# A change to a kernel

A Trainium2 kernel in Tile. Each change is traced through the code before it is run; then its result is given, and at the end why.

## The inputs

From the reference program:

~~~python
D_MODEL = 2048
BATCH = 1
SEQ = 256
DEPTH = 1
HEAD_DIM_A = 64
HQ_A = 16
HKV_A = 4
GQA_GROUP = HQ_A // HKV_A
WINDOW = 128
ROPE_THETA = 10000.0
H_B = 4
DK_B = D_MODEL // 2 // H_B
DV_B = D_MODEL // H_B
GK_RANK = 16
GK_NORMALIZER = 16.0
CHUNK = 64
D_FF = ((8 * D_MODEL // 3 + 255) // 256) * 256
CONV_WIDTH = 3
EPS = 1e-6
Q_A = HQ_A * HEAD_DIM_A
KV_A = HKV_A * HEAD_DIM_A
QK_B = H_B * DK_B
V_B = H_B * DV_B
SPLIT_SIZES = (Q_A, KV_A, KV_A, QK_B, QK_B, V_B, GK_RANK, V_B, D_MODEL, D_MODEL)
IN_COLS = sum(SPLIT_SIZES)
kernel_name = "hybrid_swa_gla_convffn_block"
_drawn_inputs = setup_inputs
def setup_inputs(seed: int = 0) -> dict:
    key = jax.random.key(seed)
    ks = jax.random.split(key, 24)
    def nrm(k, shape, scale):
        return jax.random.normal(k, shape, jnp.float32) * scale
    L, D = DEPTH, D_MODEL
    return {
        "x": nrm(ks[0], (BATCH, SEQ, D), 1.0),
        "c": nrm(ks[1], (BATCH, D), 1.0),
        "positions": jnp.broadcast_to(jnp.arange(SEQ, dtype=jnp.int32), (BATCH, SEQ)),
        "w_mod": nrm(ks[2], (L, D, 6 * D), 0.5 * D ** -0.5),
        "b_mod": nrm(ks[3], (L, 6 * D), 0.02),
        "mix_norm_pre": 1.0 + nrm(ks[4], (L, D), 0.02),
        "mix_norm_post": 1.0 + nrm(ks[5], (L, D), 0.02),
        "w_in": nrm(ks[6], (L, D, IN_COLS), D ** -0.5),
        "attn_sinks": nrm(ks[7], (L, HQ_A), 0.5),
        "w_gk_up": nrm(ks[8], (L, GK_RANK, QK_B), GK_RANK ** -0.5),
        "b_gk": nrm(ks[9], (L, QK_B), 0.1),
        "gla_norm": 1.0 + nrm(ks[10], (L, DV_B), 0.02),
        "w_branch_attn": nrm(ks[11], (L, Q_A, D), Q_A ** -0.5),
        "w_branch_gla": nrm(ks[12], (L, V_B, D), V_B ** -0.5),
        "w_out": nrm(ks[13], (L, D, D), D ** -0.5),
        "ffn_norm_pre": 1.0 + nrm(ks[14], (L, D), 0.02),
        "ffn_norm_post": 1.0 + nrm(ks[15], (L, D), 0.02),
        "w_up": nrm(ks[16], (L, D, 2 * D_FF), D ** -0.5),
        "conv_w": nrm(ks[17], (L, CONV_WIDTH, 2 * D_FF), CONV_WIDTH ** -0.5),
        "conv_b": nrm(ks[18], (L, 2 * D_FF), 0.02),
        "w_down": nrm(ks[19], (L, D_FF, D), D_FF ** -0.5),
    }
def setup_inputs(seed=0):
    import zlib
    import numpy as np
    out = dict(_drawn_inputs(seed))
    spreads = {}
    factors = {'mix_norm_pre': 5.344,
     'mix_norm_post': 8.0,
     'attn_sinks': 200.0,
     'b_gk': 4.575,
     'gla_norm': 8.0,
     'ffn_norm_pre': 20.514,
     'ffn_norm_post': 93.373,
     'conv_b': 22.205}
    for name, (base, spread) in spreads.items():
        noise = np.random.default_rng([zlib.crc32(name.encode()), seed]).standard_normal(out[name].shape)
        drawn = base * np.exp(spread * noise) if base else spread * noise
        out[name] = jnp.asarray(drawn.astype(out[name].dtype))
    for name, factor in factors.items():
        out[name] = (out[name] * factor).astype(out[name].dtype)
    return out
~~~

## The kernel

This version passes the check below. Parts that the changes do not touch are left out, as marked.

~~~python
from contextlib import ExitStack
import numpy as np
import concourse.bass as bass
import concourse.tile as tile
from concourse import mybir
from concourse._compat import with_exitstack
F32 = mybir.dt.float32
F32R = mybir.dt.float32r
I32 = mybir.dt.int32
AF = mybir.ActivationFunctionType
ALU = mybir.AluOpType
AX = mybir.AxisListType
ET = mybir.EngineType
P = 128
D = 2048
KC = D // P
TOK = 256
EPS = 1e-6
NFF = 44
NG = 22
HW = 1024
C_ID, C_INV, C_MASK, C_SCAN = 0, 128, 160, 416
C_END = 672
V_BMOD, V_PRE1, V_POST1, V_PRE2, V_POST2, V_BGK, V_SINK = 0, 96, 112, 128, 144, 160, 168
V_END = 184
W_GN, W_CW, W_CB = 0, 512, 512 + 264
W_END = 512 + 352
@with_exitstack
def block_kernel(ctx: ExitStack, tc: tile.TileContext, x, cvec, pos, idn, cst, vec, vec2, gmask,
# ... lines 30 to 32 left out
    const = ctx.enter_context(tc.tile_pool(name="const", bufs=1))
    big = ctx.enter_context(tc.tile_pool(name="big", bufs=1))
    rawp = ctx.enter_context(tc.tile_pool(name="rawp", bufs=6))
    hip = ctx.enter_context(tc.tile_pool(name="hip", bufs=3))
    lop = ctx.enter_context(tc.tile_pool(name="lop", bufs=3))
    tmp = ctx.enter_context(tc.tile_pool(name="tmp", bufs=6))
    sgp = ctx.enter_context(tc.tile_pool(name="sgp", bufs=3))
    vbp = ctx.enter_context(tc.tile_pool(name="vbp", bufs=2))
    sm = ctx.enter_context(tc.tile_pool(name="sm", bufs=4))
    psp = ctx.enter_context(tc.tile_pool(name="psp", bufs=1, space=bass.MemoryType.PSUM))
    def bank(i):
        return psp.tile([P, 512], F32, name=f"ps{i}", tag=f"b{i}")
    def region(tag, shape, name, dt=F32):
        return big.tile(shape, dt, name=name, tag=tag)
    def t2k():
        return tmp.tile([P, 512], F32, name="t2k", tag="t2k")
    def small(n, tag):
        return sm.tile([P, n], F32, name=tag, tag=tag)
    S = {}
    ident = const.tile([P, P], F32, name="ident")
    nc.sync.dma_start(out=ident, in_=idn)
    ccol = const.tile([P, KC], F32, name="ccol")
# ... lines 55 to 59 left out
    vc = const.tile([P, V_END], F32, name="vc")
    nc.sync.dma_start(out=vc, in_=vec)
    posi = const.tile([P, 2], I32, name="posi")
    cs = const.tile([P, C_END - P], F32, name="cs")
    vc2 = const.tile([P, W_END], F32, name="vc2")
    gm = const.tile([P, P], I32, name="gm")
    sqj = const.tile([P, 512], mybir.dt.bfloat16, name="sqj")
    def late_consts():
        nc.sync.dma_start(out=vc2[:, W_CW:], in_=vec2[:, W_CW:])
        nc.sync.dma_start(out=cs, in_=cst[:, P:])
        nc.sync.dma_start(out=gm, in_=gmask)
        nc.sync.dma_start(out=posi, in_=pos)
    def cc(o, n):
        return cs[:, o - P:o - P + n]
    onec = const.tile([P, 1], F32, name="onec")
    nc.gpsimd.memset(onec, 1.0)
    modc = const.tile([P, 96], F32, name="modc")
    acol = const.tile([P, 32], F32, name="acol")
    gcol = const.tile([P, 32], F32, name="gcol")
    mhalf = const.tile([P, 4], F32, name="mhalf")
    nc.gpsimd.memset(mhalf, -0.5)
    hx = region("H", [P, KC, 2, TOK], "h", F32R)
    h_hi, h_lo = hx[:, :, 0], hx[:, :, 1]
    def rstd_of(ss, n, denom):
        ms = small(n, f"ms{n}")
        nc.vector.tensor_scalar(out=ms, in0=ss, scalar1=1.0 / denom, scalar2=EPS, op0=ALU.mult, op1=ALU.add)
        rs = small(n, f"rs{n}")
        nc.gpsimd.tensor_tensor(rs, ms, mhalf[:, :n], op=ALU.pow)
        return rs
    def diag_of(rs):
        dg = sgp.tile([P, P], F32, name="diag", tag="diag", bufs=2)
        nc.vector.tensor_scalar(out=dg, in0=ident, scalar1=rs, scalar2=None, op0=ALU.mult)
        return dg
# ... lines 93 to 100 left out
        def c_diag(n):
            dg = t2k()
            for j in range(4):
                nc.vector.tensor_scalar(out=dg[:, j * P:(j + 1) * P], in0=ident, scalar1=ccol[:, 4 * n + j:4 * n + j + 1],
                                        scalar2=None, op0=ALU.mult)
            ps = bank(n)
            nc.tensor.matmul(out=ps, lhsT=ones[:, :P], rhs=dg, start=True, stop=True)
            return ps
        def c_copy(n, ps):
            nc.scalar.copy(cact[:, n * 512:(n + 1) * 512], ps)
        def sums(t):
            ssx = small(2, "ssx")
            nc.vector.scalar_tensor_tensor(out=junk[:, t, :HW], in0=xh[:, t, :HW], scalar=1.0, in1=xh[:, t, :HW],
                                           op0=ALU.mult, op1=ALU.mult, accum_out=ssx[:, 0:1])
            nc.scalar.activation(junk[:, t, HW:], xh[:, t, HW:], AF.Square, accum_out=ssx[:, 1:2])
            return ssx
        def scale(ssx):
            ssy = small(1, "ssy")
            nc.vector.tensor_tensor(ssy, ssx[:, 0:1], ssx[:, 1:2], op=ALU.add)
            return diag_of(rstd_of(ssy, 1, float(D)))
# ... lines 121 to 139 left out
    items = []
    def mod_item(idx, post=None):
        items.append(dict(kind="mod", src=wM[idx], n=D, idx=idx, post=post))
    def bias_item(c):
        items.append(dict(kind="bias", src=wS[c], n=D, c=c))
    def w_item(src, n, mm, side=1, hold=None):
        items.append(dict(kind="w", src=src, n=n, mm=mm, side=side, hold=hold))
    def mod_proc(it, half, raw):
# ... lines 148 to 159 left out
    def bias_proc(it, half, raw):
        c = it["c"]
        sh = modc[:, c:c + 1]
        if c == 0 and half == 0:
            S["E"] = region("E", [P, 2, D], "bias_v")
        acc = S["E"][:, 0, half * HW:(half + 1) * HW]
        if c == 0:
            nc.vector.tensor_scalar(out=acc, in0=raw, scalar1=sh, scalar2=None, op0=ALU.mult)
        else:
            nc.vector.scalar_tensor_tensor(out=acc, in0=raw, scalar=sh, in1=acc, op0=ALU.mult, op1=ALU.add)
        if c == KC - 1 and half:
            side.append(bias_side())
    def load(it, half):
        w = min(it["n"], HW)
        raw = rawp.tile([P, HW], F32, name="raw", tag="raw")
        it["raw", half] = raw[:, :w]
        nc.sync.dma_start(out=raw[:, :w], in_=it["src"][:, half * HW:half * HW + w])
    def prep(it, half):
        raw = it.pop(("raw", half))
# ... lines 179 to 187 left out
        else:
            hi = hip.tile([P, HW], F32R, name="hi", tag="hi")
            lo = lop.tile([P, HW], F32R, name="lo", tag="lo")
# ... lines 191 to 196 left out
    side = []
    at_bufs = []
    def side_step(n=1):
        for _ in range(n):
            while side:
                try:
                    next(side[0])
                    break
                except StopIteration:
                    side.pop(0)
    def mm3(o, lh, ll, rh, rl, start, stop):
        nc.tensor.matmul(out=o, lhsT=lh, rhs=rh, start=start, stop=False)
        nc.tensor.matmul(out=o, lhsT=lh, rhs=rl, start=False, stop=False)
        nc.tensor.matmul(out=o, lhsT=ll, rhs=rh, start=False, stop=stop)
    def split_to(hi_ap, lo_ap, src_ap):
        nc.scalar.copy(hi_ap, src_ap)
        nc.vector.tensor_tensor(lo_ap, src_ap, hi_ap.bitcast(F32), op=ALU.subtract)
    def outer_mm(c, n_all, x_of, evac, split=False, mid=None):
        def one(c, t, n, hi, lo):
            xh_, xl_ = x_of()
            i = 4 * t + n
            if c == 0:
                S["acc", i] = bank(i)
            ns = slice((n % 2) * 512, (n % 2 + 1) * 512)
            ts = slice(t * P, (t + 1) * P)
            mm3(S["acc", i], xh_(c)[:, ts], xl_(c)[:, ts], hi[:, ns], lo[:, ns], c == 0, c == n_all - 1)
            if c == n_all - 1:
                evac(t, n, S["acc", i])
        def go(it, half, hi, lo):
            if not split or c < n_all - 3:
                for n in (2 * half, 2 * half + 1):
                    for t in range(2):
                        one(c, t, n, hi, lo)
                return
            for n in (2 * half, 2 * half + 1):
                one(c, 0, n, hi, lo)
            S["held", c, half] = (hi, lo)
            if c == n_all - 1 and half == 1:
                cs_ = range(n_all - 3, n_all)
                for c_, n in [(c_, n) for c_ in cs_ for n in range(4)] if mid else [(c_, n) for n in range(4) for c_ in cs_]:
                    if n == 2 and c_ == n_all - 1 and mid:
                        mid()
                    one(c_, 1, n, *S["held", c_, n // 2])
        return go
    def half_mm(bi, half, hi, lo, x2, nk):
        if half == 0:
            S["hb"] = bank(bi)
        ps = S["hb"]
        for j in range(8):
            c = half * 8 + j
            fs = slice(j * P, (j + 1) * P)
            a = (ps, hi[:, fs], x2[:, c].rearrange("p s t -> p (s t)"))
            b = (ps[:, :TOK], lo[:, fs], x2[:, c, 0])
            for o, w, m in ((a, b) if c < nk - 1 else (b, a)):
                nc.tensor.matmul(out=o, lhsT=w, rhs=m, start=c == 0 and o is ps, stop=c == nk - 1 and o is ps)
        return ps if (half + 1) * 8 == nk else None
    def halves(o, ps, scale=1.0):
        nc.scalar.activation(o, ps[:, TOK:], AF.Copy, scale=scale)
        nc.vector.scalar_tensor_tensor(out=o, in0=ps[:, :TOK], scalar=scale, in1=o, op0=ALU.mult, op1=ALU.add)
        return o
    def make_h1(c):
        def go():
            a = acol[:, c:c + 1]
            nc.vector.scalar_tensor_tensor(out=a, in0=modc[:, 16 + c:17 + c], scalar=1.0,
                                           in1=vc[:, V_PRE1 + c:V_PRE1 + c + 1], op0=ALU.add, op1=ALU.mult)
            nc.scalar.activation(h_hi[:, c], xnT[:, c], AF.Copy, scale=a)
            nc.vector.scalar_tensor_tensor(out=h_lo[:, c], in0=xnT[:, c], scalar=a, in1=h_hi[:, c].bitcast(F32),
                                           op0=ALU.mult, op1=ALU.subtract)
        return go
    def make_h2(c):
        def go():
            ht = t2k()[:, :TOK]
            nc.scalar.activation(ht, xnT[:, c], AF.Identity, scale=acol[:, c:c + 1], bias=modc[:, c:c + 1])
            split_to(h_hi[:, c], h_lo[:, c], ht)
        return go
    def h_of():
        return lambda c: h_hi[:, c], lambda c: h_lo[:, c]
    def evac_1(t, n, ps):
        if t == 0 and n == 0:
            S["C"] = region("C", [P, 4096], "qkv")
            S["qkv"] = S["C"][:, 0:3072].rearrange("p (t n) -> p t n", t=2)
            S["vb", 3] = vbp.tile([P, 2, 512], F32, name="vb", tag="vb")
        dst = S["vb", 3][:, t] if n == 3 else S["qkv"][:, t, n * 512:(n + 1) * 512]
        if t == 0:
            nc.scalar.copy(dst, ps)
        else:
            nc.vector.tensor_copy(dst, ps)
    for c in range(KC):
        mod_item(16 + c, post=make_h1(c))
        w_item(wS[c], D, outer_mm(c, KC, h_of, evac_1), side=0)
    def evac_2(t, n, ps):
        if t == 0 and n == 0:
            S["gs"] = region("A", [P, 2, D], "gs")
        g = S["gs"][:, t, n * 512:(n + 1) * 512]
        nc.scalar.activation(g, ps, AF.Silu)
        nc.vector.tensor_tensor(g, g, vc2[:, W_GN:W_GN + 512], op=ALU.mult)
    for c in range(KC):
        mod_item(c, post=make_h2(c))
        w_item(wOG[c], D, outer_mm(c, KC, h_of, evac_2), side=0)
        if c == 12:
            items[-1]["start"] = lambda: nc.sync.dma_start(out=vc2[:, :W_CW], in_=vec2[:, :W_CW])
    cos2 = const.tile([P, 2, 64], F32, name="cos2")
    sin2 = const.tile([P, 2, 64], F32, name="sin2")
    def rope_tables():
        posf = small(2, "posf")
        nc.vector.tensor_copy(posf, posi)
        tb = t2k()
        ang, kk, r = (tb[:, i * 64:(i + 1) * 64] for i in range(3))
# ... lines 305 to 307 left out
        MAGIC = 12582912.0
# ... lines 309 to 318 left out
        PI = 3.1415925
# ... lines 320 to 327 left out
        nc.vector.tensor_scalar(out=sin2[:, :, 0:32], in0=sin2[:, :, 32:64], scalar1=-1.0, scalar2=None,
                                op0=ALU.mult)
    def gk_mm(it, half, hi, lo):
        ps = bank(0)
        for c in range(KC):
            nc.tensor.matmul(out=ps[:32], lhsT=hi[:, c * 32:(c + 1) * 32], rhs=hx[:, c].rearrange("p s t -> p (s t)"),
                             start=c == 0, stop=c == KC - 1)
        S["bsc"] = bf1[:, 0]
        halves(S["bsc"][:32, 8], ps[:32])
# ... lines 337 to 369 left out
    def qk_mm(f, n):
        def go(it, half, hi, lo):
            if n == 0 and half == 0:
                S["qkb"] = bf1[:, 1]
            ps = half_mm(1 - n % 2, half, hi, lo, hx, KC)
            if ps is None:
                return
            halves(S["qkb"][:, f], ps, 0.0625 if f < 8 else 1.0)
            if n % 4 == 3:
                side.append(gla_scores(n // 4))
        return go
    bias_q = list(range(KC))
    rest = list(range(32, 48)) + list(range(64, 80)) + list(range(48, 64))
    def extra(k=1):
        for _ in range(k):
            if bias_q:
                bias_item(bias_q.pop(0))
            elif rest:
                mod_item(rest.pop(0))
    w_item(wGK, 256, gk_mm, side=0)
# ... lines 390 to 402 left out
    def make_at():
        for i in range(4):
            if i < 2:
                a = S["C"][:, 3072 + 384 * i:3456 + 384 * i].rearrange("p (a b) -> p a b", a=3)
            else:
                a = const.tile([P, 3, P], F32, name=f"at{i}")
            nc.gpsimd.memset(a, 0.0)
            at_bufs.append(a)
# ... lines 411 to 416 left out
        def v4(a):
            return a.rearrange("p (f n c) -> p f n c", f=2, c=64)
        def v3(a):
            return a.rearrange("p (f t) -> p f t", f=2)
# ... lines 421 to 456 left out
        at = at_bufs[h]
# ... lines 458 to 474 left out
    def gla_out(h):
        at = at_bufs[h]
        vb = S["vb", h]
        gs = S["gs"]
        on = []
        ss = small(2, "ssg")
        pss = []
        for t in range(2):
# ... lines 483 to 486 left out
            else:
                nc.tensor.matmul(out=ps, lhsT=at[:, 1], rhs=vb[:, 0], start=True, stop=False)
                nc.tensor.matmul(out=ps, lhsT=at[:, 2], rhs=vb[:, 1], start=False, stop=True)
            o = t2k()
            nc.scalar.activation(o, ps, AF.Square, accum_out=ss[:, t:t + 1])
            on.append(o)
        rs = rstd_of(ss, 2, 512.0)
        for t in range(2):
            nc.vector.scalar_tensor_tensor(out=on[t], in0=pss[t], scalar=rs[:, t:t + 1],
                                           in1=gs[:, t, h * 512:(h + 1) * 512], op0=ALU.mult, op1=ALU.mult)
        yield
        if "ob" not in S:
            S["ob"] = region("BF", [P, 16, 2, TOK], "ob", F32R)
        ob_hi, ob_lo = S["ob"][:, :, 0], S["ob"][:, :, 1]
        for t in range(2):
            pt = bank(6 + t)
            for j in range(4):
                nc.tensor.transpose(pt[:, j * P:(j + 1) * P], on[t][:, j * P:(j + 1) * P], ident)
            split_to(ob_hi[:, 4 * h:4 * h + 4, t * P:(t + 1) * P], ob_lo[:, 4 * h:4 * h + 4, t * P:(t + 1) * P],
                     pt.rearrange("p (j t) -> p j t", t=P))
        S["outs"] = S.get("outs", 0) + 1
        yield
    def drain_outs():
        while S.get("outs", 0) < 4:
            side_step()
    def blk_mm(bi, u):
        def go(it, half, hi, lo):
            if u == 0 and half == 0:
                S["bacc"] = [bank(2 - 2 * (bi % 2)), bank(3 - 2 * (bi % 2))]
            acc = S["bacc"]
            for t in range(2):
                ts = slice(t * P, (t + 1) * P)
                for kk in range(2):
                    c = u * 4 + half * 2 + kk
                    ns = slice(kk * 512, (kk + 1) * 512)
                    mm3(acc[t], h_hi[:, c, ts], h_lo[:, c, ts], hi[:, ns], lo[:, ns], c == 0, c == KC - 1)
            if u < 3 or half == 0:
                return
            if bi == 0:
                v = vbp.tile([P, 2, 512], F32, name="vb", tag="vb")
            else:
                v = S["E"][:, 1, (bi - 1) * 1024:bi * 1024].rearrange("p (t e) -> p t e", t=2)
            S["vb", bi] = v
            for t in range(2):
                nc.scalar.copy(v[:, t], acc[t])
            side.append(gla_out(bi))
            if bi == 2:
                side.append(attn_side())
        return go
    for bi in range(3):
        for u in range(4):
            w_item(wV[bi, u], D, blk_mm(bi, u))
            if u != 1 or bi == 2:
                extra()
    def bias_side():
        on = t2k()[:, :P]
        nc.gpsimd.memset(on, 1.0)
        onr = sgp.tile([P, P], F32R, name="ones", tag="diag", bufs=2)
        nc.scalar.copy(onr, on)
        for pair in ((3, 0), (1, 2)):
            parts = []
            for n in pair:
                hl = [tmp.tile([P, 512], F32R, name="bias_s", tag="t2k") for _ in range(2)]
                split_to(hl[0], hl[1], S["E"][:, 0, n * 512:(n + 1) * 512])
                parts.append(hl)
            yield
            for n, hl in zip(pair, parts):
                ps = bank(4 + n)
                for i in range(2):
                    nc.tensor.matmul(out=ps, lhsT=onr, rhs=hl[i], start=i == 0, stop=i == 1)
                for t in range(2):
                    dst = S["vb", 3][:, t] if n == 3 else S["qkv"][:, t, n * 512:(n + 1) * 512]
                    nc.vector.tensor_tensor(dst, ps, dst, op=ALU.add)
        yield
        yield from gla_out(3)
    def attn_side():
        qkv = S["qkv"]
        S["E2"] = region("E", [P, 4096], "tT")
        tT = S["E2"][:, 0:2560].rearrange("p (c t) -> p c t", t=TOK)
        oa = region("A", [P, 8, 2, TOK], "oa", F32R)
        oa_hi, oa_lo = oa[:, :, 0], oa[:, :, 1]
        S["oa"] = oa
        amask = cc(C_MASK, 256)
        for t in range(2):
            for n in range(3):
                w = 512 if n < 2 else 256
                nh = w // 64
                rw = qkv[:, t, n * 512:n * 512 + w].rearrange("p (h d) -> p h d", d=64)
                s3 = t2k()[:, :w].rearrange("p (h d) -> p h d", d=64)
                cb = cos2[:, t].unsqueeze(1).to_broadcast([P, nh, 64])
                sa = sin2[:, t, 0:32].unsqueeze(1).to_broadcast([P, nh, 32])
                sb = sin2[:, t, 32:64].unsqueeze(1).to_broadcast([P, nh, 32])
                nc.vector.tensor_tensor(s3[:, :, 0:32], rw[:, :, 32:64], sa, op=ALU.mult)
                nc.vector.tensor_tensor(s3[:, :, 32:64], rw[:, :, 0:32], sb, op=ALU.mult)
                nc.vector.tensor_tensor(rw, rw, cb, op=ALU.mult)
                nc.vector.tensor_tensor(rw, rw, s3, op=ALU.add)
            yield
        yield
        for t in range(2):
            for q, (c0, n) in enumerate(((0, 4), (4, 4), (8, 2))):
                pt = bank((6, 7, 2)[q])
                for j in range(n):
                    nc.tensor.transpose(pt[:, j * P:(j + 1) * P], qkv[:, t, (c0 + j) * P:(c0 + j + 1) * P], ident)
                nc.scalar.copy(tT[:, c0:c0 + n, t * P:(t + 1) * P],
                               pt[:, :n * P].rearrange("p (c t) -> p c t", t=P))
            yield
        def scores(g, t):
            gp, par = g // 2, g % 2
            b0 = 64 * par
            nb = t + 1
            nk = P * nb
            hn = 4 // nb
            sc = [t2k() for _ in range(nb)]
            mx = small(4, "mx")
            sk = vc[:, V_SINK + g * 4:V_SINK + g * 4 + 4]
            for u in range(nb):
                ps = bank(2 + u)
                for j in range(hn):
                    jj = u * hn + j
                    nc.tensor.matmul(out=ps[:, j * nk:(j + 1) * nk],
                                     lhsT=tT[b0:b0 + 64, gp * 4 + jj, t * P:(t + 1) * P],
                                     rhs=tT[b0:b0 + 64, 8 + gp, 0:nk], start=True, stop=True)
                for j in range(hn):
                    jj = u * hn + j
                    nc.vector.tensor_tensor_reduce(sc[u][:, j * nk:(j + 1) * nk], ps[:, j * nk:(j + 1) * nk],
                                                   amask[:, 256 - nk:256], 0.125, sk[:, jj:jj + 1], ALU.add, ALU.max,
                                                   mx[:, jj:jj + 1])
            nm = small(4, "nm")
            es = small(4, "es")
            dn = small(4, "dn")
            nc.vector.tensor_scalar(out=nm, in0=mx, scalar1=-1.0, scalar2=None, op0=ALU.mult)
            nc.vector.tensor_tensor(es, sk, mx, op=ALU.subtract)
            nc.scalar.activation(es, es, AF.Exp)
            for jj in range(4):
                sl = sc[jj // hn][:, (jj % hn) * nk:(jj % hn + 1) * nk]
                nc.scalar.activation(sl, sl, AF.Exp, bias=nm[:, jj:jj + 1], accum_out=dn[:, jj:jj + 1])
            nc.vector.tensor_tensor(dn, dn, es, op=ALU.add)
            nc.vector.reciprocal(dn, dn)
            for jj in range(4):
                sl = sc[jj // hn][:, (jj % hn) * nk:(jj % hn + 1) * nk]
                nc.scalar.activation(sl, sl, AF.Copy, scale=dn[:, jj:jj + 1])
            return sc
        def ptrans(g, t, sc):
            nb = t + 1
            nk = P * nb
            hn = 4 // nb
            res = []
            for kb in range(nb):
                ps = bank(4 + kb)
                for jj in range(4):
                    u, j = jj // hn, jj % hn
                    nc.tensor.transpose(ps[:, jj * P:(jj + 1) * P],
                                        sc[u][:, j * nk + kb * P:j * nk + (kb + 1) * P], ident)
                pT = t2k()
                nc.scalar.copy(pT, ps)
                res.append(pT)
            return res
        def pv(g, t, pT):
            gp, par = g // 2, g % 2
            b0 = 64 * par
            nb = t + 1
            ps = bank(6 + (g * 2 + t) % 2)
            for kb in range(nb):
                nc.tensor.matmul(out=ps[b0:b0 + 64, :], lhsT=qkv[:, kb, 1280 + g * 64:1280 + (g + 1) * 64],
                                 rhs=pT[kb], start=(kb == 0), stop=(kb == nb - 1))
            ha = oa_hi[b0:b0 + 64, gp * 4:(gp + 1) * 4, t * P:(t + 1) * P]
            la = oa_lo[b0:b0 + 64, gp * 4:(gp + 1) * 4, t * P:(t + 1) * P]
            split_to(ha, la, ps[b0:b0 + 64, :].rearrange("p (j t) -> p j t", t=P))
        order = [(g, t) for g in range(4) for t in range(2)]
        sc_q, pt_q = [], []
        for s in range(len(order) + 2):
            if s >= 2:
                pv(*pt_q.pop(0))
            if 1 <= s <= len(order):
                g, t, sc = sc_q.pop(0)
                pt_q.append((g, t, ptrans(g, t, sc)))
            if s < len(order):
                g, t = order[s]
                sc_q.append((g, t, scores(g, t)))
            yield
            yield
    def gate_mm(f, br, bi):
        def go(it, half, hi, lo):
            ps = half_mm(bi, half, hi, lo, hx, KC)
            if ps is None:
                return
            sg = sgp.tile([P, TOK], F32, name="sg", tag="sg")
            nc.scalar.activation(sg, halves(sg, ps), AF.Sigmoid)
            S["sg", br, f] = sg
        return go
    def tb(f):
        if f < 8:
            if ("tb", f // 4) not in S:
                S["tb", f // 4] = vbp.tile([P, 4, TOK], F32, name="tb", tag="vb")
            return S["tb", f // 4][:, f % 4]
        t_, o_ = (S["C"], 3072 + (f - 8) * TOK) if f < 12 else (S["E2"], 2560 + (f - 12) * TOK)
        return t_[:, o_:o_ + TOK]
    def ob_mm(f, bi):
        def go(it, half, hi, lo):
            ps = half_mm(bi, half, hi, lo, S["ob"], KC)
            if ps is None:
                return
            o = halves(tb(f), ps)
            nc.vector.tensor_tensor(o, o, S.pop(("sg", 1, f)), op=ALU.mult)
        return go
    def oa_mm(f, bi):
        def go(it, half, hi, lo):
            ps = half_mm(bi, half, hi, lo, S["oa"], 8)
            if f == 0:
                mg = region("BF", [P, 2, 16, TOK], "mg", F32R)
                S["mgd"] = mg[:, 0], mg[:, 1]
            sg = S.pop(("sg", 0, f))
            sa = halves(sgp.tile([P, TOK], F32, name="sa", tag="sg"), ps)
            nc.vector.tensor_tensor(sg, sa, sg, op=ALU.mult)
            nc.vector.tensor_tensor(sg, sg, tb(f), op=ALU.add)
            split_to(S["mgd"][0][:, f], S["mgd"][1][:, f], sg)
        return go
    seq = [("g", 0), ("g", 1)]
    for f in range(16):
        seq += ([("g", f + 2)] if f < 14 else []) + [("o", f)]
    for u, (kind, f) in enumerate(seq):
        if kind == "g":
            w_item(wGB[f], D, gate_mm(f, 1, u % 2), side=2 if u == 1 else 1)
        else:
            w_item(wBB[f], D, ob_mm(f, u % 2))
            if f == 0:
                items[-1]["start"] = drain_outs
        if u >= 3 and u % 4:
            extra()
    for f in range(16):
        w_item(wGA[f], D, gate_mm(f, 0, (2 * f) % 4))
        if f == 10:
            items[-1]["start"] = lambda: side.append(resid_side())
        w_item(wBA[f], 1024, oa_mm(f, (2 * f + 1) % 4))
        extra()
    def bcast_row(key, cols, banks):
        on = t2k()[:, :P]
        nc.gpsimd.memset(on, 1.0)
        onr = sgp.tile([P, P], F32R, name="ones", tag="diag", bufs=2)
        nc.scalar.copy(onr, on)
        sp = small(32, "sp")
        hc, lc = sp[:, :16].bitcast(F32R), sp[:, 16:].bitcast(F32R)
        split_to(hc, lc, cols)
        for n in range(4):
            if n % 2 == 0:
                S[key, n // 2] = vbp.tile([P, 1024], F32, name="row", tag="vb")
            ps = bank(banks[n % len(banks)])
            dgs = []
            for part in (0, 16):
                dg = tmp.tile([P, 512], F32R, name="dgr", tag="t2k")
                nc.vector.tensor_tensor(dg.rearrange("p (c q) -> p c q", q=P), ident.unsqueeze(1).to_broadcast([P, 4, P]),
                                        sp[:, part + 4 * n:part + 4 * n + 4].unsqueeze(2).to_broadcast([P, 4, P]),
                                        op=ALU.mult)
                dgs.append(dg)
            yield
            for i, dg in enumerate(dgs):
                nc.tensor.matmul(out=ps, lhsT=onr, rhs=dg, start=i == 0, stop=i == 1)
            nc.scalar.copy(S[key, n // 2][:, (n % 2) * 512:(n % 2 + 1) * 512], ps)
    def row(key, n):
        return S[key, n // 2][:, (n % 2) * 512:(n % 2 + 1) * 512]
    def resid_side():
        nc.vector.tensor_tensor(gcol[:, 0:16], modc[:, 32:48], vc[:, V_POST1:V_POST1 + 16], op=ALU.mult)
        yield from bcast_row("g1r", gcol[:, 0:16], (4, 5, 6, 7))
        yield
    def load_x():
        S["xr"] = region("E", [P, 2, D], "xr")
        for t in range(2):
            nc.sync.dma_start(out=S["xr"][:, t], in_=x[t])
    def g2_side():
        nc.vector.tensor_tensor(gcol[:, 16:32], modc[:, 80:96], vc[:, V_POST2:V_POST2 + 16], op=ALU.mult)
        yield from bcast_row("g2r", gcol[:, 16:32], (4, 5, 6, 7))
        yield
    def rstd4(ss):
        jk, ms, rs = small(4, "r4j"), small(1, "r4m"), small(1, "r4r")
        nc.vector.tensor_scalar(out=jk, in0=ss, scalar1=1.0 / D, scalar2=EPS, op0=ALU.mult, op1=ALU.add, accum_out=ms)
        nc.gpsimd.tensor_tensor(rs, ms, mhalf[:, :1], op=ALU.pow)
        return rs
    def evac_out(t, n, ps):
        if n == 0:
            if t == 0:
                S["x1"] = region("A", [P, 2, D], "x1")
            S["ss4"] = small(4, "ss4")
            S["yg"] = []
        nc.scalar.activation(sqj, ps, AF.Square, accum_out=S["ss4"][:, n:n + 1])
        yg = t2k()
        nc.vector.tensor_tensor(yg, ps, row("g1r", n), op=ALU.mult)
        S["yg"].append(yg)
        if n < 3:
            return
# ... lines 776 to 781 left out
        for n in range(4):
            ns = slice(n * 512, (n + 1) * 512)
            nc.vector.scalar_tensor_tensor(out=x1[:, ns], in0=S["yg"][n], scalar=rs, in1=xr[:, ns], op0=ALU.mult,
                                           op1=ALU.add)
            nc.scalar.activation(sqj, x1[:, ns], AF.Square, accum_out=ss[:, n:n + 1])
        if t == 1:
            h2_lo_(0, 2)
# ... lines 789 to 796 left out
    def h2_first():
        nc.vector.scalar_tensor_tensor(out=acol[:, 16:32], in0=modc[:, 64:80], scalar=1.0,
                                       in1=vc[:, V_PRE2:V_PRE2 + 16], op0=ALU.add, op1=ALU.mult)
        S["h2x"] = region("H", [P, KC, 2, TOK], "h2", F32R)
        S["h2"] = S["h2x"][:, :, 0], S["h2x"][:, :, 1]
        for n in range(4):
            h2_mm(0, n)
        for n in range(2):
            h2_act(0, n)
            h2_hi(0, n)
            h2_lo_(0, n)
    def h2_second():
        wm = bank(7)
        for _ in range(40):
            nc.tensor.matmul(out=wm[:, :TOK], lhsT=S["mgd"][0][:, 0, :P], rhs=S["mgd"][0][:, 0], start=True, stop=True)
        for n in range(4):
            h2_mm(1, n)
        for n in range(4):
            h2_act(1, n)
            h2_hi(1, n)
            h2_lo_(1, n)
    def h2_mm(t, n):
        pt = bank(4 * t + n)
        S["h2p", t, n] = pt
        for j in range(4):
            c = 4 * n + j
            nc.tensor.matmul(out=pt[:, j * P:(j + 1) * P], lhsT=S["x1"][:, t, c * P:(c + 1) * P], rhs=S["dg", t],
                             start=True, stop=True)
    def h2_act(t, n):
        ht = t2k()
        S["h2t", t, n] = ht
        pt = S["h2p", t, n]
        for j in range(3):
            c = 4 * n + j
            nc.scalar.activation(ht[:, j * P:(j + 1) * P], pt[:, j * P:(j + 1) * P], AF.Identity,
                                 scale=acol[:, 16 + c:17 + c], bias=modc[:, 48 + c:49 + c])
    def h2_hi(t, n):
        ht, pt = S["h2t", t, n], S["h2p", t, n]
        c = 4 * n + 3
        nc.vector.tensor_scalar(out=ht[:, 3 * P:], in0=pt[:, 3 * P:], scalar1=acol[:, 16 + c:17 + c],
                                scalar2=modc[:, 48 + c:49 + c], op0=ALU.mult, op1=ALU.add)
        nc.vector.tensor_copy(S["h2"][0][:, 4 * n:4 * n + 4, t * P:(t + 1) * P],
                              ht.rearrange("p (j t) -> p j t", t=P))
    def h2_lo_(t, n):
        hv = S["h2"][0][:, 4 * n:4 * n + 4, t * P:(t + 1) * P]
        nc.vector.tensor_tensor(S["h2"][1][:, 4 * n:4 * n + 4, t * P:(t + 1) * P],
                                S["h2t", t, n].rearrange("p (j t) -> p j t", t=P), hv.bitcast(F32), op=ALU.subtract)
    def mg_of():
        return lambda c: S["mgd"][0][:, c], lambda c: S["mgd"][1][:, c]
    for c in range(KC):
        w_item(wO[c], D, outer_mm(c, KC, mg_of, evac_out, True, h2_first),
               hold={KC - 3: ("H", True, 0), KC - 2: ("C", True, 0)}.get(c))
        items[-1]["wo"] = c
        if c == 2:
            items[-1]["start"] = load_x
        if c in (0, 1, 2, 4, 5, 6, 8, 10, 12):
            extra()
    assert not rest and not bias_q
    act = {}
    def act_hi(i):
        return act["a"][:, i] if i < 16 else act["c"][:, i - 16]
    def act_lo(i):
        return act["b"][:, i] if i < 16 else act["c"][:, 8 + i - 16]
    def up_mm(i, part, gi):
        def go(it, half, hi, lo):
            if part == 0 and gi == 0 and half == 0:
                ab = region("BF", [P, 2, 16, TOK], "act_ab", F32R)
                act["a"], act["b"] = ab[:, 0], ab[:, 1]
                act["c"] = region("E", [P, 16, TOK], "act_c", F32R)
            ps = half_mm(2 * (gi % 2) + part, half, hi, lo, S["h2x"], KC)
            if ps is None:
                return
            if part == 0:
                S["z"] = t2k()
            z = S["z"][:, part * TOK:(part + 1) * TOK]
            f = part * NFF + i
            w0, w1, w2 = (vc2[:, W_CW + k * 88 + f:W_CW + k * 88 + f + 1] for k in range(3))
            u = halves(sgp.tile([P, TOK], F32, name="u", tag="sg"), ps)
            nc.scalar.activation(z, u, AF.Identity, scale=w2, bias=vc2[:, W_CB + f:W_CB + f + 1])
            nc.vector.scalar_tensor_tensor(out=z[:, 1:], in0=u[:, 0:TOK - 1], scalar=w1, in1=z[:, 1:],
                                           op0=ALU.mult, op1=ALU.add)
            nc.vector.scalar_tensor_tensor(out=z[:, 2:], in0=u[:, 0:TOK - 2], scalar=w0, in1=z[:, 2:],
                                           op0=ALU.mult, op1=ALU.add)
            if part == 0:
                nc.scalar.activation(z, z, AF.Silu)
            else:
                zg = S["z"][:, 0:TOK]
                nc.vector.tensor_tensor(z, z, zg, op=ALU.mult)
                split_to(act_hi(gi), act_lo(gi), z)
        return go
    def evac_y1(t, n, ps):
        if t == 0 and n == 0:
            S["y1"] = region("C", [P, 2, D], "y1")
        dst = S["y1"][:, t, n * 512:(n + 1) * 512]
        if t:
            nc.vector.tensor_copy(dst, ps)
        else:
            nc.scalar.copy(dst, ps)
    def evac_y2(t, n, ps):
# ... lines 896 to 899 left out
        def gate(m):
            yg = t2k()
            (nc.gpsimd if m < 2 + t else nc.vector).tensor_tensor(yg, y1[:, m * 512:(m + 1) * 512], row("g2r", m),
                                                                  op=ALU.mult)
            S["yg"].append(yg)
        ns = slice(n * 512, (n + 1) * 512)
        nc.vector.tensor_tensor(y1[:, ns], ps, y1[:, ns], op=ALU.add)
        nc.scalar.activation(sqj, y1[:, ns], AF.Square, accum_out=S["ss4"][:, n:n + 1])
        gate(n)
        if n < 3:
            return
        rs = rstd4(S["ss4"])
        for n in range(4):
            ns = slice(n * 512, (n + 1) * 512)
            y = y1[:, ns]
            nc.vector.scalar_tensor_tensor(out=y, in0=S["yg"][n], scalar=rs, in1=S["x1"][:, t, ns], op0=ALU.mult,
                                           op1=ALU.add)
            nc.sync.dma_start(out=out[t * P:(t + 1) * P, ns], in_=y)
    g2m = list(range(80, 96))
    for grp in range(2):
        for gi in range(NG):
            i = grp * NG + gi
            w_item(wU[i], D, up_mm(i, 0, gi))
            if grp == 0 and gi == 0:
                items[-1]["start"] = h2_second
                items[-1]["up0"] = True
            if grp == 1 and gi == 2:
                items[-1]["start"] = lambda: side.append(g2_side())
            w_item(wU[NFF + i], D, up_mm(i, 1, gi))
        for gi in range(NG):
            w_item(wD[grp * NG + gi], D, outer_mm(gi, NG, lambda: (act_hi, act_lo), evac_y2 if grp else evac_y1, bool(grp)),
                   hold={NG - 3: ("H", True, 0), NG - 2: ("H", False, 4)}.get(gi) if grp else None)
            if grp == 0 and gi % 4:
                mod_item(g2m.pop(0))
    assert not g2m
    LD, PR = 6, 3
    parts = []
    for k, it in enumerate(items):
        nh = -(-it["n"] // HW)
        parts += [(it, hf, hf == nh - 1) for hf in range(nh)]
    n = len(parts)
    loaded = 0
    late = []
    S["prep_up"] = lambda: prep(*late.pop(0)[:2])
    for q in range(n + PR):
        if q >= PR:
            it, hf, last = parts[q - PR]
            if hf == 0 and "start" in it:
                it["start"]()
            if it["kind"] == "w":
                it["mm"](it, hf, *it.pop(("w", hf)))
                if last:
                    side_step(it["side"])
        if q < n:
            while loaded < min(q + LD, n):
                load(*parts[loaded][:2])
                loaded += 1
            if q >= PR and it.get("wo") == KC - 1:
                late.append(parts[q])
            else:
                prep(*parts[q][:2])
        if q >= PR and "up0" in it and hf == 0:
            for pt in late:
                prep(*pt[:2])
    assert not side
def _pack_a(w):
    k, f = w.shape
    return np.ascontiguousarray(w.reshape(k // P, P, f // P, P).transpose(2, 1, 0, 3)).reshape(f // P, P, k)
def _arrays(inp):
    g = {k: np.asarray(v) for k, v in inp.items()}
    f32 = np.float32
    w_in = g["w_in"][0]
    a = {}
    a["x"] = np.ascontiguousarray(g["x"][0].reshape(2, P, D))
    a["cvec"] = np.ascontiguousarray(g["c"].reshape(KC, P).T)
    a["pos"] = np.ascontiguousarray(g["positions"][0].reshape(2, P).T)
    cst = np.zeros((P, C_END), f32)
    cst[:, C_ID:C_ID + P] = np.eye(P, dtype=f32)
    cst[:, C_INV:C_INV + 32] = (10000.0 ** (-np.arange(0, 64, 2, dtype=np.float64) / 64)).astype(f32)
    i = np.arange(P)[:, None]
    j = np.arange(2 * P)[None]
    dist = P + i - j
    cst[:, C_MASK:C_MASK + 256] = np.where((dist >= 0) & (dist < P), 0.0, -1e30)
    cst[:, C_SCAN:C_SCAN + TOK] = (np.arange(TOK) % 64 != 0)
    a["cst"] = cst
    a["idn"] = np.ascontiguousarray(cst[:, C_ID:C_ID + P])
    def cols(v):
        return v.reshape(-1, P).T
    a["vec"] = np.ascontiguousarray(np.concatenate(
        [cols(g["b_mod"][0]), cols(g["mix_norm_pre"][0]), cols(g["mix_norm_post"][0]), cols(g["ffn_norm_pre"][0]),
         cols(g["ffn_norm_post"][0]), cols(g["b_gk"][0]), np.broadcast_to(g["attn_sinks"][0], (P, 16))], axis=1))
    a["vec2"] = np.ascontiguousarray(np.concatenate(
        [np.broadcast_to(g["gla_norm"][0], (P, 512))] + [cols(g["conv_w"][0][k]) for k in range(3)]
        + [cols(g["conv_b"][0])], axis=1))
    jj, ii = np.arange(P)[:, None], np.arange(P)[None]
    a["gmask"] = ((jj <= ii) & (jj // 64 == ii // 64)).astype(np.int32)
    a["wgkup"] = np.ascontiguousarray(g["w_gk_up"][0].reshape(16, 2, 512).transpose(1, 0, 2))
    a["wM"] = np.ascontiguousarray(g["w_mod"][0].T).reshape(96, P, D)
    heads = [(2 * gp + par) * 4 + jj for gp in range(2) for jj in range(4) for par in range(2)]
    qcols = np.concatenate([np.arange(h * 64, h * 64 + 64) for h in heads])
    scols = np.concatenate([qcols, np.arange(1024, 1536), np.arange(5120, 5632)])
    a["wS"] = np.ascontiguousarray(w_in[:, scols]).reshape(16, P, D)
    a["wGK"] = np.ascontiguousarray(w_in[:, 5632:5648].reshape(16, P, 16).transpose(1, 0, 2)).reshape(P, 256)
    a["wQK"] = _pack_a(w_in[:, 1536:3584])
    a["wV"] = np.stack([w_in[:, o:o + 512].reshape(4, 4, P, 512).transpose(0, 2, 1, 3).reshape(4, P, D)
                        for o in (3584, 4096, 4608)])
    a["wOG"] = np.ascontiguousarray(w_in[:, 5648:7696]).reshape(16, P, D)
    a["wGA"] = _pack_a(w_in[:, 7696:9744])
    a["wGB"] = _pack_a(w_in[:, 9744:11792])
    a["wBA"] = _pack_a(g["w_branch_attn"][0][qcols])
    a["wBB"] = _pack_a(g["w_branch_gla"][0])
    a["wO"] = np.ascontiguousarray(g["w_out"][0]).reshape(16, P, D)
    a["wU"] = _pack_a(g["w_up"][0])
    a["wD"] = np.ascontiguousarray(g["w_down"][0]).reshape(NFF, P, D)
    return a
_ORDER = ["x", "cvec", "pos", "idn", "cst", "vec", "vec2", "gmask", "wgkup", "wM", "wS", "wOG", "wGK", "wQK", "wV",
          "wGA", "wGB", "wBA", "wBB", "wO", "wU", "wD"]
def kernel(**inputs):
    import concourse.bacc as _bacc
    from concourse.bass_utils import run_bass_kernel_spmd as _run
    nc = _bacc.Bacc("TRN2", target_bir_lowering=False, num_devices=1)
    arrs = _arrays(inputs)
    arrays, args = {}, []
    for name in _ORDER:
        v = arrs[name]
        arrays[f"in_{name}_dram"] = v
        args.append(nc.dram_tensor(f"in_{name}_dram", v.shape, mybir.dt.from_np(v.dtype), kind="ExternalInput").ap())
    o = nc.dram_tensor("out_0_dram", (TOK, D), F32, kind="ExternalOutput").ap()
    with tile.TileContext(nc) as tc:
        block_kernel(tc, *args, o)
    r = _run(nc, [arrays], core_ids=[0])
    return r.results[0]["out_0_dram"].reshape(1, TOK, D)
~~~

## The check

Each version is built for the chip and then run in the instruction-level simulator with its race detector on. The run must end, and the outputs must be finite and agree with the reference within bounds. A version can fail by a data race, a semaphore race, a deadlock, NaN or inf, wrong values, a read of memory that it has not written, or a refusal by the build. The simulator fills memory that was never written with NaN and refuses most reads of bytes that still belong to an earlier tile. Tile gives a tile its slot at its first write; tiles of one tag take their slots in the order in which the code first writes them, while other ready work may be reordered; a deadlock over slots is found when the kernel is built.

## Change 1, to the kernel above

~~~diff
--- before.py
+++ after.py
@@ -665,60 +665,77 @@
                 sc_q.append((g, t, scores(g, t)))
             yield
             yield
-    def gate_mm(f, br, bi):
+    def tok_mm(x_of, u, nk, banks, evac):
         def go(it, half, hi, lo):
-            ps = half_mm(bi, half, hi, lo, hx, KC)
-            if ps is None:
-                return
-            sg = sgp.tile([P, TOK], F32, name="sg", tag="sg")
-            nc.scalar.activation(sg, halves(sg, ps), AF.Sigmoid)
-            S["sg", br, f] = sg
+            if u == 0 and half == 0:
+                S["tacc"] = [bank(i) for i in banks]
+            xh_, xl_ = x_of()
+            for t in range(2):
+                ts = slice(t * P, (t + 1) * P)
+                for kk in range(2):
+                    c = u * 4 + half * 2 + kk
+                    ns = slice(kk * 512, (kk + 1) * 512)
+                    mm3(S["tacc"][t], xh_(c)[:, ts], xl_(c)[:, ts], hi[:, ns], lo[:, ns], c == 0, c == nk - 1)
+                if c == nk - 1:
+                    evac(t, S["tacc"][t])
         return go
-    def tb(f):
-        if f < 8:
-            if ("tb", f // 4) not in S:
-                S["tb", f // 4] = vbp.tile([P, 4, TOK], F32, name="tb", tag="vb")
-            return S["tb", f // 4][:, f % 4]
-        t_, o_ = (S["C"], 3072 + (f - 8) * TOK) if f < 12 else (S["E2"], 2560 + (f - 12) * TOK)
-        return t_[:, o_:o_ + TOK]
-    def ob_mm(f, bi):
-        def go(it, half, hi, lo):
-            ps = half_mm(bi, half, hi, lo, S["ob"], KC)
-            if ps is None:
-                return
-            o = halves(tb(f), ps)
-            nc.vector.tensor_tensor(o, o, S.pop(("sg", 1, f)), op=ALU.mult)
+    def tb(n):
+        if ("tb", n) not in S:
+            if n in (1, 2):
+                S["tb", n] = vbp.tile([P, 2, 512], F32, name="tb", tag="vb")
+            else:
+                S["tb", n] = (S["C"][:, 3072:4096] if n == 0 else S["E2"][:, 2560:3584]).rearrange("p (t e) -> p t e", t=2)
+        return S["tb", n]
+    def gb_evac(n):
+        return lambda t, ps: nc.scalar.activation(tb(n)[:, t], ps, AF.Sigmoid)
+    def ob_evac(n):
+        return lambda t, ps: nc.vector.tensor_tensor(tb(n)[:, t], ps, tb(n)[:, t], op=ALU.mult)
+    def ga_evac(n):
+        def go(t, ps):
+            S["sg", t] = t2k()
+            nc.scalar.activation(S["sg", t], ps, AF.Sigmoid)
         return go
-    def oa_mm(f, bi):
-        def go(it, half, hi, lo):
-            ps = half_mm(bi, half, hi, lo, S["oa"], 8)
-            if f == 0:
+    def oa_evac(n):
+        def go(t, ps):
+            if n == 0 and t == 0:
                 mg = region("BF", [P, 2, 16, TOK], "mg", F32R)
                 S["mgd"] = mg[:, 0], mg[:, 1]
-            sg = S.pop(("sg", 0, f))
-            sa = halves(sgp.tile([P, TOK], F32, name="sa", tag="sg"), ps)
-            nc.vector.tensor_tensor(sg, sa, sg, op=ALU.mult)
-            nc.vector.tensor_tensor(sg, sg, tb(f), op=ALU.add)
-            split_to(S["mgd"][0][:, f], S["mgd"][1][:, f], sg)
+            sg = S["sg", t]
+            nc.vector.tensor_tensor(sg, ps, sg, op=ALU.mult)
+            nc.vector.tensor_tensor(sg, sg, tb(n)[:, t], op=ALU.add)
+            side.append(mg_side(n, t, sg))
         return go
-    seq = [("g", 0), ("g", 1)]
-    for f in range(16):
-        seq += ([("g", f + 2)] if f < 14 else []) + [("o", f)]
-    for u, (kind, f) in enumerate(seq):
-        if kind == "g":
-            w_item(wGB[f], D, gate_mm(f, 1, u % 2), side=2 if u == 1 else 1)
-        else:
-            w_item(wBB[f], D, ob_mm(f, u % 2))
-            if f == 0:
-                items[-1]["start"] = drain_outs
-        if u >= 3 and u % 4:
-            extra()
-    for f in range(16):
-        w_item(wGA[f], D, gate_mm(f, 0, (2 * f) % 4))
-        if f == 10:
-            items[-1]["start"] = lambda: side.append(resid_side())
-        w_item(wBA[f], 1024, oa_mm(f, (2 * f + 1) % 4))
-        extra()
+    def mg_side(n, t, sg):
+        pt = bank(4 + t)
+        for j in range(4):
+            nc.tensor.transpose(pt[:, j * P:(j + 1) * P], sg[:, j * P:(j + 1) * P], ident)
+        hl = [m[:, 4 * n:4 * n + 4, t * P:(t + 1) * P] for m in S["mgd"]]
+        split_to(*hl, pt.rearrange("p (j t) -> p j t", t=P))
+        yield
+    def ob_of():
+        return lambda c: S["ob"][:, c, 0], lambda c: S["ob"][:, c, 1]
+    def oa_of():
+        return lambda c: S["oa"][:, c, 0], lambda c: S["oa"][:, c, 1]
+    k = 0
+    for n in range(4):
+        for u in range(8):
+            if u < 4:
+                w_item(wGB[n, u], D, tok_mm(h_of, u, KC, (0, 1), gb_evac(n)), side=2 if k == 1 else 1)
+            else:
+                w_item(wBB[n, u - 4], D, tok_mm(ob_of, u - 4, KC, (0, 1), ob_evac(n)))
+                if k == 4:
+                    items[-1]["start"] = drain_outs
+            if k >= 3 and k % 4:
+                extra()
+            k += 1
+    for n in range(4):
+        for u in range(6):
+            if u < 4:
+                w_item(wGA[n, u], D, tok_mm(h_of, u, KC, (0, 1), ga_evac(n)), side=2 if u < 2 else 1)
+            else:
+                w_item(wBA[n, u - 4], D, tok_mm(oa_of, u - 4, 8, (2, 3), oa_evac(n)))
+            if u < 4:
+                extra()
     def bcast_row(key, cols, banks):
         on = t2k()[:, :P]
         nc.gpsimd.memset(on, 1.0)
@@ -746,7 +763,7 @@
         return S[key, n // 2][:, (n % 2) * 512:(n % 2 + 1) * 512]
     def resid_side():
         nc.vector.tensor_tensor(gcol[:, 0:16], modc[:, 32:48], vc[:, V_POST1:V_POST1 + 16], op=ALU.mult)
-        yield from bcast_row("g1r", gcol[:, 0:16], (4, 5, 6, 7))
+        yield from bcast_row("g1r", gcol[:, 0:16], (6, 7))
         yield
     def load_x():
         S["xr"] = region("E", [P, 2, D], "xr")
@@ -847,6 +864,8 @@
         w_item(wO[c], D, outer_mm(c, KC, mg_of, evac_out, True, h2_first),
                hold={KC - 3: ("H", True, 0), KC - 2: ("C", True, 0)}.get(c))
         items[-1]["wo"] = c
+        if c == 1:
+            items[-1]["start"] = lambda: side.append(resid_side())
         if c == 2:
             items[-1]["start"] = load_x
         if c in (0, 1, 2, 4, 5, 6, 8, 10, 12):
@@ -965,6 +984,10 @@
 def _pack_a(w):
     k, f = w.shape
     return np.ascontiguousarray(w.reshape(k // P, P, f // P, P).transpose(2, 1, 0, 3)).reshape(f // P, P, k)
+def _pack_b(w):
+    k, f = w.shape
+    return np.ascontiguousarray(w.reshape(k // 512, 4, P, f // 512, 512).transpose(3, 0, 2, 1, 4)).reshape(
+        f // 512, k // 512, P, D)
 def _arrays(inp):
     g = {k: np.asarray(v) for k, v in inp.items()}
     f32 = np.float32
@@ -1001,13 +1024,12 @@
     a["wS"] = np.ascontiguousarray(w_in[:, scols]).reshape(16, P, D)
     a["wGK"] = np.ascontiguousarray(w_in[:, 5632:5648].reshape(16, P, 16).transpose(1, 0, 2)).reshape(P, 256)
     a["wQK"] = _pack_a(w_in[:, 1536:3584])
-    a["wV"] = np.stack([w_in[:, o:o + 512].reshape(4, 4, P, 512).transpose(0, 2, 1, 3).reshape(4, P, D)
-                        for o in (3584, 4096, 4608)])
+    a["wV"] = _pack_b(w_in[:, 3584:5120])
     a["wOG"] = np.ascontiguousarray(w_in[:, 5648:7696]).reshape(16, P, D)
-    a["wGA"] = _pack_a(w_in[:, 7696:9744])
-    a["wGB"] = _pack_a(w_in[:, 9744:11792])
-    a["wBA"] = _pack_a(g["w_branch_attn"][0][qcols])
-    a["wBB"] = _pack_a(g["w_branch_gla"][0])
+    a["wGA"] = _pack_b(w_in[:, 7696:9744])
+    a["wGB"] = _pack_b(w_in[:, 9744:11792])
+    a["wBA"] = _pack_b(g["w_branch_attn"][0][qcols])
+    a["wBB"] = _pack_b(g["w_branch_gla"][0])
     a["wO"] = np.ascontiguousarray(g["w_out"][0]).reshape(16, P, D)
     a["wU"] = _pack_a(g["w_up"][0])
     a["wD"] = np.ascontiguousarray(g["w_down"][0]).reshape(NFF, P, D)
~~~

### Trace

1. Hunks in order.
 - `gate_mm`, `tb(f)`, `ob_mm`, `oa_mm` become `tok_mm` plus evac closures. Gate and branch products turn token-major, with `S["tacc"]` in banks (0, 1) or (2, 3). `tb(n)` lives in `S["C"][:, 3072:4096]`, two tiles of tag "vb", and `S["E2"][:, 2560:3584]`. `S["sg", t]` moves to tag "t2k".
 - `mg_side` (new) transposes `sg` through `bank(4 + t)` into `S["mgd"]`, from the `side` queue.
 - The item loops have 32 items for gla, then 24 for attention; `drain_outs` moves to `k == 4`.
 - `resid_side` uses banks (6, 7) instead of (4, 5, 6, 7).
 - In the `wO` loop, `c == 1` now appends `resid_side`; earlier this happened at `f == 10` of the gate loop.
 - `_pack_b` repacks wV, wGA, wGB, wBA, wBB.

2. Packing. `_pack_b` gives (f//512, k//512, P, 4·512). In `tok_mm`, `c = u * 4 + half * 2 + kk`. For u=0, half 0, the pair is c=0,1 at columns 0:512 and 512:1024. For u=2, half 1, it is c=10,11; for u=3, half 1, it is c=14,15. Block j of row group u is weight row chunk 4u+j, which matches. wBA has k=1024, shape (4, 2, P, D), and c ends at 7 with `nk` 8. wV yields (3, 4, P, D) with the same element order as the old stack. Rows of wBA keep `[qcols]`, matching `oa` chunk gp*4+jj. The indices agree.

3. Number of extras. The old loops gave 22 (u from 3 to 31, not multiples of 4), then 16, then 9. The new ones give 22 from `k >= 3 and k % 4`, 4·4 = 16 from `u < 4`, and 9. So `assert not rest and not bias_q` is unaffected.

4. Does `tb(0)` overwrite `at_bufs[0]` and `[1]` (C columns 3072:3840) too early? `gb_evac(0)` writes at k=3, before `drain_outs` at k=4. The readers are the first chunks of `gla_out(0)` and `gla_out(1)`, queued after wV[0,3] and wV[1,3]. From wV[0,3] through k=2 there are 9 + (1+2+1) = 13 side steps. `gla_out(1)` reaches its first chunk on the fifth step, that of wV[1,3], if no score steps are left over, and `bias_side` is queued behind it. The yield count of `gla_scores` is left out, so the margin of eight steps is not provable, though it is wide. Heads 2 and 3 use const tiles and are not touched.

5. Tag "vb", two slots. The order of tiles is vb 3, vb 0, tb 1 (k=11), tb 2 (k=19), then the two `g1r` rows. vb 3 and vb 0 are last read in `gla_out`, which the drain at k=4 completes. tb 1 and tb 2 are last read by `oa_evac(1)` and `oa_evac(2)`, before wO. No cycle there. `S["E2"]` is set in the first step of `attn_side`, after k=3, and `tb(3)` is first called at k=27, so the name exists.

6. Is `oa` complete before wBA[0,0]? `attn_side` has 2+1+2+20 = 25 yields; starting at k=3 it ends at k=27. It is complete before the attention gates. Its "t2k" tiles therefore do not coincide with `S["sg", t]`. Its banks 2 to 7 stay clear of `tacc` in 0 and 1 during that phase. The banks of the first chunk of `gla_out` are partly left out; a use of 0 or 1 there would meet the live `tacc`, and nothing is assumed about it.

7. Operands. `ob_evac` and `oa_evac` give VectorE one PSUM input and one SBUF input, and `split_to` in `mg_side` does likewise; the Trainium skill's PSUM page allows at most one PSUM tensor input. GpSimd touches none of these tiles. Each `tacc` accumulates one 512-column fp32 group in its own bank, with start on c=0 only.

8. When is `mg_side` issued? At wBA[n,1], half 1, `oa_evac` appends `mg_side(n,0)` and `mg_side(n,1)`; the step after that item runs only the first. For n=0, 1, 2 the next wGA item has `side=2` and runs the second, with banks 4 and 5 free. For n=3 the next w item is wO[0], whose mm comes before its side step. The mod items between them take no side step.

9. What does wO[0] hold? In `outer_mm`, `if not split or c < n_all - 3` is true for c=0 (0 < 13), so both t are issued. `i = 4 * t + n` and `S["acc", i] = bank(i)` give banks 0, 4, 1, 5 in half 0 and 2, 6, 3, 7 in half 1. All eight banks, one buffer each (`psp`, bufs=1), are held until each one's evac at c=15.

10. Then the side step after wO[0] pops `mg_side(3,0)` and runs `mg_side(3,1)`: `pt = bank(4 + t)` with t=1 is bank 5. Its first write comes after that of `S["acc", 5]`, so it needs that tile's release. The release follows `evac_out(1, 1, ...)`, which follows the matmul of c=15. The matmuls at c=12 to 15 for t=1 read `S["mgd"]` chunks 12:16, columns 128:256, which only `mg_side(3,1)` writes from `pt`. The chain closes: pt waits on acc 5, acc 5 waits on mgd chunks 12 to 15, and they wait on pt. Could reordering of ready work break it? No: each link is a data or slot dependency.

11. `resid_side`, appended at the start of wO[1], repeats the pattern. Its `ps = bank(banks[n % len(banks)])` takes bank 6 at n=0, behind `S["acc", 6]`. acc 6 is t=1, n=2, and is released only after `nc.vector.tensor_tensor(yg, ps, row("g1r", n), op=ALU.mult)` with n=2. That row is copied from bank 6 at n=2 of `bcast_row`. A second cycle, again independent of schedule. The old placement at `f == 10` finished the row before wO took all the banks.

12. Weighing. The packing, the counts, the "vb" tiles and the operands close; the margin in step 4 and the hidden bank in step 6 remain open but are only possible faults. Steps 10 and 11 are certain on every schedule and concern PSUM slots, so they are met while the kernel is built. The forecast is a deadlock over banks 5 and 6, before any value is computed.

Verdict before the run: it deadlocks (chance of passing: 3 in 100).

### Result

The version deadlocked.

~~~text
DeadlockException: Deadlock detected!
Tile ps5_6473 (needed by I-6474, InstMatmult from kernel.py::711) is waiting for a slot of tag 'b5' of pool 'psp' (bufs=1); all of that tag's slots are held by ps5_6449.
Tile hi_6546 (needed by I-6548, InstTensorCopy from kernel.py::212) is waiting for a slot of tag 'hi' (without tag= or offset=, a tile's tag is its name) of pool 'hip' (bufs=3); all of that tag's slots are held by hi_6482, hi_6488, hi_6540.
Tile dgr_6648 (needed by I-6649, InstTensorTensor from kernel.py::754) is waiting for a slot of tag 't2k' of pool 'tmp' (bufs=6); all of that tag's slots are held by dgr_6534, dgr_6536, dgr_6589, dgr_6591, dgr_6646, t2k_6334.
Tile raw_6605 (needed by I-6606, InstDMACopy from kernel.py::176) is waiting for a slot of tag 'raw' (without tag= or offset=, a tile's tag is its name) of pool 'rawp' (bufs=6); all of that tag's slots are held by raw_6480, raw_6508, raw_6538, raw_6544, raw_6550, raw_6599.
If the tiles on a line above must be live at the same time, raise bufs= for their tag or give some of them another tag.
  line 1050, in kernel: with tile.TileContext(nc) as tc:
~~~

## Trying a fix

Step 10 found it: `ps5_6473`, waiting for tag 'b5' held by `ps5_6449`, is that step's bank 5 cycle. The waiting `dgr_6648` belongs to `resid_side`, the second cycle of step 11. Both generators must finish before wO[0].

~~~diff
--- before.py
+++ after.py
@@ -733,6 +733,8 @@
             if u < 4:
                 w_item(wGA[n, u], D, tok_mm(h_of, u, KC, (0, 1), ga_evac(n)), side=2 if u < 2 else 1)
+                if n == 3 and u == 0:
+                    items[-1]["start"] = lambda: side.append(resid_side())
             else:
-                w_item(wBA[n, u - 4], D, tok_mm(oa_of, u - 4, 8, (2, 3), oa_evac(n)))
+                w_item(wBA[n, u - 4], D, tok_mm(oa_of, u - 4, 8, (2, 3), oa_evac(n)), side=2 if u == 5 else 1)
             if u < 4:
                 extra()
@@ -865,6 +867,4 @@
                hold={KC - 3: ("H", True, 0), KC - 2: ("C", True, 0)}.get(c))
         items[-1]["wo"] = c
-        if c == 1:
-            items[-1]["start"] = lambda: side.append(resid_side())
         if c == 2:
             items[-1]["start"] = load_x
~~~

Two steps after each wBA[n,1] run both `mg_side` generators. `resid_side` needs five steps; wGA[3,0] to wGA[3,3] give six, so it ends before wO[0]. Its rows take the two "vb" slots after `oa_evac(1)` and `oa_evac(2)`, and modc columns 32:48 are complete by then. Banks 6 and 7 are idle. The left-out banks and score steps remain the risk, along with any value fault that the deadlock hid; neither looks likely. Chance of passing: 85 in 100.

The patched version passed the check.

The run confirms that the cycles of steps 10 and 11 are gone; it was not run on a chip, and neither hunk was tested alone. The patch cures the fault. It gives up overlapping `resid_side` with wO, and leaving `mg_side` for the next gates. "Both generators must finish before wO[0]" is too strong: each piece needs only its bank before the accumulator that takes that bank. The line for `dgr_6648` shows `resid_side` waiting for a slot of tag 't2k'; it does not name bank 6, so the messages do not report the second cycle by themselves.

## Why change 1 failed

The rule comes from the code: `psp` has `bufs=1`, so a bank's next tile waits until the last use of the tile written before it. Work that an accumulator's matmuls or its evacuation still need, and that goes through the accumulator's own bank, must therefore take that bank before the accumulator does. Before the change `oa_mm` wrote `S["mgd"]` with `split_to` inside the item itself, with no transpose bank and no queued piece.

The build stops while the instructions are being ordered, so no program exists and nothing reaches a chip.

The trace in hindsight. Steps 8 to 10 decided it. One slip does not touch the verdict: step 8's last sentence speaks of mod items between `wBA[3,1]` and `wO[0]`, but there are none, since `extra()` runs only for `u < 4` in that loop. The extras (22, 16, 9), the 13 side steps and the 25 yields recount correctly.

Step 4's "`bias_side` is queued behind it" rests on left-out lines, as does its margin; step 6 marked its hidden bank as open. The patched version leaves these places as they were and passed, so neither was a fault that the check could find.

The second cycle in step 11, over bank 6, follows from the printed code but was not run separately. The patched version does not have it: `resid_side` starts at `wGA[3, 0]`, and its five yields are used up by the end of `wGA[3, 2]`.

To carry over. When work is deferred to a side queue, check whether any piece is issued after a phase has taken the single-buffered PSUM bank that the piece writes, where the phase needs the piece's result before it releases that bank. Count the side steps up to the point where the phase first writes that bank.
